# A change to a kernel

A Trainium2 kernel in raw Bass. Each change is traced through the code before it is run; then its result is given, and at the end why.

## The inputs

From the reference program:

~~~python
D_MODEL = 2048
BATCH = 1
SEQ = 512
DEPTH = 1
CHUNK = 64
Q_BLOCK = 128
EPS = 1e-6
ATT_HEADS = 8
ATT_KV_HEADS = 2
HEAD_DIM = 128
ATT_WIDTH = ATT_HEADS * HEAD_DIM
KV_WIDTH = ATT_KV_HEADS * HEAD_DIM
IDX_HEADS = 16
IDX_DIM = 64
INDEX_TOPK = 256
ROPE_THETA = 500000.0
ROPE_FRACTION = 4
SSM_GROUP_CH = 16
SSM_GROUPS = 32
SSM_WIDTH = SSM_GROUPS * SSM_GROUP_CH
SSM_STATE = 64
DT_MIN = 0.001
DT_MAX = 0.1
N_BRANCH = 2
SPLITS = (ATT_WIDTH, KV_WIDTH, KV_WIDTH, ATT_WIDTH,
          IDX_HEADS * IDX_DIM, IDX_DIM, IDX_HEADS,
          SSM_WIDTH, SSM_WIDTH,
          N_BRANCH * D_MODEL)
IN_WIDTH = sum(SPLITS)
kernel_name = "hybrid_dsa_s5_gated_merge"
_drawn_inputs = setup_inputs
def setup_inputs(seed: int = 0) -> dict:
    key = jax.random.key(seed)
    ks = jax.random.split(key, 20)
    f32 = jnp.float32
    def nrm(k, shape, scale):
        return jax.random.normal(k, shape, f32) * scale
    x = jax.random.normal(ks[0], (BATCH, SEQ, D_MODEL), f32)
    offset = jax.random.randint(ks[1], (BATCH, 1), 0, 4096, dtype=jnp.int32)
    positions = offset + jnp.arange(SEQ, dtype=jnp.int32)[None, :]
    g_norm = 1.0 + nrm(ks[2], (DEPTH, D_MODEL), 0.01)
    w_in = nrm(ks[3], (DEPTH, D_MODEL, IN_WIDTH), D_MODEL ** -0.5)
    b_merge = nrm(ks[4], (DEPTH, N_BRANCH * D_MODEL), 0.01)
    a_re = -0.5 + nrm(ks[5], (DEPTH, SSM_GROUPS, SSM_STATE), 0.01)
    a_im = (math.pi * jnp.arange(SSM_STATE, dtype=f32))[None, None, :] + nrm(ks[6], (DEPTH, SSM_GROUPS, SSM_STATE), 0.01)
    log_dt = jax.random.uniform(ks[7], (DEPTH, SSM_GROUPS), f32, math.log(DT_MIN), math.log(DT_MAX))
    ssm_b_re = nrm(ks[8], (DEPTH, SSM_GROUPS, SSM_STATE, SSM_GROUP_CH), (2 * SSM_GROUP_CH) ** -0.5)
    ssm_b_im = nrm(ks[9], (DEPTH, SSM_GROUPS, SSM_STATE, SSM_GROUP_CH), (2 * SSM_GROUP_CH) ** -0.5)
    ssm_c_re = nrm(ks[10], (DEPTH, SSM_GROUPS, SSM_GROUP_CH, SSM_STATE), SSM_STATE ** -0.5)
    ssm_c_im = nrm(ks[11], (DEPTH, SSM_GROUPS, SSM_GROUP_CH, SSM_STATE), SSM_STATE ** -0.5)
    ssm_d = nrm(ks[12], (DEPTH, SSM_GROUPS, SSM_GROUP_CH), 1.0)
    w_glu = nrm(ks[13], (DEPTH, SSM_WIDTH, SSM_WIDTH), SSM_WIDTH ** -0.5)
    b_glu = nrm(ks[14], (DEPTH, SSM_WIDTH), 0.01)
    w_att_out = nrm(ks[15], (DEPTH, ATT_WIDTH, D_MODEL), ATT_WIDTH ** -0.5)
    w_ssm_out = nrm(ks[16], (DEPTH, SSM_WIDTH, D_MODEL), SSM_WIDTH ** -0.5)
    w_out = nrm(ks[17], (DEPTH, D_MODEL, D_MODEL), D_MODEL ** -0.5)
    g_final = 1.0 + nrm(ks[18], (D_MODEL,), 0.01)
    return {"x": x, "positions": positions, "g_norm": g_norm, "w_in": w_in, "b_merge": b_merge,
            "a_re": a_re, "a_im": a_im, "log_dt": log_dt, "ssm_b_re": ssm_b_re, "ssm_b_im": ssm_b_im,
            "ssm_c_re": ssm_c_re, "ssm_c_im": ssm_c_im, "ssm_d": ssm_d, "w_glu": w_glu, "b_glu": b_glu,
            "w_att_out": w_att_out, "w_ssm_out": w_ssm_out, "w_out": w_out, "g_final": g_final}
def setup_inputs(seed=0):
    import zlib
    import numpy as np
    out = dict(_drawn_inputs(seed))
    spreads = {}
    factors = {'g_norm': 8.0,
     'b_merge': 42.529,
     'a_re': 64.0,
     'a_im': 48.168,
     'log_dt': 49.48,
     'ssm_b_re': 64.0,
     'ssm_b_im': 64.0,
     'ssm_c_re': 64.0,
     'ssm_c_im': 64.0,
     'b_glu': 64.0,
     'g_final': 32.297}
    for name, (base, spread) in spreads.items():
        noise = np.random.default_rng([zlib.crc32(name.encode()), seed]).standard_normal(out[name].shape)
        drawn = base * np.exp(spread * noise) if base else spread * noise
        out[name] = __import__('jax').numpy.asarray(drawn.astype(out[name].dtype))
    for name, factor in factors.items():
        out[name] = (out[name] * factor).astype(out[name].dtype)
    return out
~~~

## The kernel

This version passes the check below. Parts that the changes do not touch are left out, as marked.

~~~python
from contextlib import ExitStack
import concourse.bass as bass
import numpy as np
from concourse import mybir
F32 = mybir.dt.float32
F32R = mybir.dt.float32r
I32 = mybir.dt.int32
ALU = mybir.AluOpType
ACT = mybir.ActivationFunctionType
AX_X = mybir.AxisListType.X
P = 128
SEQ = 512
D = 2048
TOK = SEQ // P
KD = D // P
EPS = 1e-6
HEADS, KV_HEADS, HD = 8, 2, 128
ATT_W, KV_W = HEADS * HD, KV_HEADS * HD
IDX_HEADS, IDX_DIM, TOPK, CHUNK = 16, 64, 128, 64
THETA = 500000.0
GROUPS, GCH, STATE = 32, 16, 64
SSM_W = GROUPS * GCH
PAIRS = GROUPS // 2
QUADS = PAIRS // 4
WIDTHS = (ATT_W, KV_W, KV_W, ATT_W, IDX_HEADS * IDX_DIM, IDX_DIM, IDX_HEADS, SSM_W, SSM_W, 2 * D)
COL_Q, COL_K, COL_V, COL_AG, COL_QI, COL_KI, COL_WI, COL_U, COL_SG, COL_MERGE = (
    int(c) for c in np.cumsum((0,) + WIDTHS[:-1]))
W_BLOCKS = ((COL_QI, 8), (COL_K, 2), (COL_V, 2), (COL_Q, 8), (COL_AG, 8), (COL_U, 4), (COL_SG, 4), (COL_MERGE, 32))
W_TILE = {col + P * i: n for n, (col, i) in enumerate((c, i) for c, m in W_BLOCKS for i in range(m))}
HALF = D // 2
UNIT = 2048
SLOTS = 3
# ... lines 33 to 36 left out
PI = float(np.pi)
INV_2PI = float(1.0 / (2.0 * np.pi))
TILES = PAIRS // 2
# ... lines 40 to 54 stand in the diff
for _name, _n, _k in SEGMENTS:
    UNIT0[_name], TILE0[_name] = _u, _t
    _u, _t = _u + _n, _t + _n * _k
ITEMS_PER_UNIT = 4
LAG = 4
EARLY_ITEMS = 2
WARM = 4
# ... lines 62 to 67 stand in the diff
def quarter_at(n):
    half, run, k = step_at(n)
    return half * 7 * HALF_K + (3 * k, 3 * HALF_K + 2 * k, 5 * HALF_K + 2 * k)[run]
# ... lines 71 to 77 left out
    for _ in range(3):
# ... lines 79 to 83 left out
def constants():
    row = np.arange(P)
    freq = np.zeros((P, 4), np.float32)
    for dim, first, rows in ((IDX_DIM, 0, row[0:16]), (IDX_DIM, IDX_DIM, row[64:80]), (HD, 32, row[32:64])):
# ... lines 88 to 93 left out
    parity = (row[:, None] // GCH) % 2 == (row[None, :] // STATE)
# ... lines 95 to 104 left out
            "w_tiles": np.stack([w_in[:, :, col:col + P] for col in cols]),
            "x_fm": np.ascontiguousarray(given["x"][0].T.reshape(KD, P, SEQ).transpose(1, 0, 2)),
            "params": np.ascontiguousarray(np.concatenate(params, axis=1))}
def hybrid_kernel(nc, x, positions, b_re, b_im, c_re, c_im, w_glu, w_att_out, w_ssm_out, w_out, g_final,
# ... lines 109 to 111 left out
    w_glu_v = w_glu[0].rearrange("(k p) n -> p k n", p=P)
    w_out_v = w_out[0].rearrange("(k p) n -> p k n", p=P)
# ... lines 114 to 119 stand in the diff
        def region(size):
            at = cursor[0]
            cursor[0] += size
            return at
# ... lines 124 to 131 stand in the diff
        w_hi = at("w_hi", region(8 * KB * SLOTS), [SLOTS, UNIT], F32R)
        uT_at = region(8 * KB)
        uT = at("uT", uT_at, [QUADS, SEQ])
        ident = at("ident", region(KB // 2), [P])
        cols = at("cols", region(32), [4])
        g_cols = at("g_cols", region(160), [40])
        small = at("small", region(960), [240])
        row = at("row", region(2 * KB), [SEQ])
        ones = at("ones", region(KB // 2), [P])
        ang = at("ang", region(4 * KB), [2, SEQ])
# ... lines 142 to 148 left out
        def take(name, shape, dt=F32):
            size = int(np.prod(shape)) * 4
            here = o[0]
# ... lines 152 to 168 left out
        ya = at("ya", r1, [KD, SEQ])
        r2 = region(32 * KB)
# ... lines 171 to 185 left out
        parity = at("parity", o[0], [P])
# ... lines 187 to 191 left out
        y_raw = take("y_raw", [2, HALVES])
        u_turn = take("u_turn", [2, HALVES])
        assert o[0] <= r2 + 16 * KB
        gate_s = at("gate_s", r2, [QUADS, SEQ])
# ... lines 196 to 201 stand in the diff
        r3 = region(16 * KB)
        square = at("square", r3 + 8 * KB, [D])
        o[0] = r3
# ... lines 205 to 207 left out
        assert o[0] + 9 * KB <= r3 + 16 * KB
        probs = take("probs", [3, SEQ])
        assert o[0] <= r3 + 16 * KB
        a_lo = at("a_lo", r3, [HEADS, SEQ], F32R)
# ... lines 212 to 217 stand in the diff
        assert o[0] <= r3 + 16 * KB
        r4 = region(4 * KB)
        gate = at("gate", r4, [2, SEQ])
# ... lines 221 to 227 left out
        wide = [ctx.enter_context(nc.psum_tensor(f"banks{2 * i}", [P, 2, 512], F32)) for i in range(4)]
        banks = [wide[i // 2][:, i % 2, :] for i in range(8)]
        stream_bank, pair_bank, turn_bank, sum_bank = banks[0:2], banks[2:4], banks[4:6], banks[6:8]
        def sem(name):
            return ctx.enter_context(nc.semaphore(name))
        raw_loaded = [sem(f"raw_loaded{i}") for i in range(SLOTS)]
        high_done, split_done = sem("high_done"), sem("split_done")
        tile_done, tile_free = sem("tile_done"), sem("tile_free")
# ... lines 236 to 259 left out
        u_moved, y_moved = ([sem(f"{n}{i}") for i in range(2)] for n in ("u_moved", "y_moved"))
        y_copied = sem("y_copied")
        bu_done, bu_used, x_ready, y_done, gelu_done = (
            sem(n) for n in ("bu_done", "bu_used", "x_ready", "y_done", "gelu_done"))
        gate_ready, gate_used = sem("gate_ready"), sem("gate_used")
        s_ready, g_ready, m_high, m_low = sem("s_ready"), sem("g_ready"), sem("m_high"), sem("m_low")
        bank_taken, squares_done, final_done, stored = (sem(n) for n in ("bank_taken", "squares_done", "final_done", "stored"))
        scale_ready, final_rest_done, first_squared, first_scaled = (sem(n) for n in ("scale_ready", "final_rest_done", "first_squared", "first_scaled"))
        gf_loaded = sem("gf_loaded")
        res_loaded = [sem(f"res_loaded{half}") for half in range(2)]
        q_loaded = [sem(f"q_loaded{i}") for i in range(8)]
# ... lines 271 to 276 stand in the diff
            for name, n, k in reversed(SEGMENTS):
                if u >= UNIT0[name]:
                    return TILE0[name] + (u - UNIT0[name] + 1) * k
            return 0
        def q_parts(h):
            i = h // 2
            return q_even[:, i, :] if h % 2 == 0 else q_odd_a[:, i, :] if i < 2 else q_odd_b[:, i - 2, :]
# ... lines 284 to 293 stand in the diff
        SPLIT_ORDER = [(0, k) for k in range(5)] + [which for n in sorted(SPLIT_AT) for which in SPLIT_AT[n]]
        LAST_TOKENS = (2, 3, 0, 1)
        a_banks, b_banks, c_banks, d_banks = banks[0:2], banks[2:4], banks[4:6], banks[6:8]
# ... lines 297 to 320 left out
        def _(sp):
            def raw(slot, k):
                return w_raw[:, slot, :].rearrange("p (k n) -> p k n", k=k)
            def load(u, k, source):
                if u >= SLOTS:
                    sp.wait_ge(tile_done, tiles_through(u - SLOTS))
                sp.dma_start(raw(u % SLOTS, k), source).then_inc(raw_loaded[u % SLOTS], 16)
            def w_in_cols(col):
                return w_tiles[W_TILE[col]]
# ... lines 330 to 339 left out
            first = raw(1, KD)
# ... lines 341 to 356 left out
            def turn_u(T):
                i, a = T // 2, T % 2
                if T >= 2:
                    sp.wait_ge(y_done, 4 * T - 4)
                else:
                    sp.wait_ge(tile_done, TILE0["merge0"])
                    sp.wait_ge(u_scaled, QUADS)
                for b in range(2):
                    for par_ in range(2):
                        sp.dma_start(u_turn[64 * b + 32 * par_:64 * b + 32 * par_ + 32, T % 2, :],
                                     uT[64 * a + 32 * b:64 * a + 32 * b + 32, i, par_ * HALVES:(par_ + 1) * HALVES]
# ... lines 368 to 373 stand in the diff
                if n >= 6 and n % 2 == 0 and n // 2 <= TILES:
                    turn_u(n // 2 - 1)
            load(UNIT0["glu"], 4, w_glu_v)
            for i, u in enumerate(units("merge1_first")):
# ... lines 378 to 385 stand in the diff
                g = quarter_at(n)
                for g_ in range(g + first, min(g + end, RING)):
                    slot = (RING_START + g_) % RING // 4
                    sp.wait_ge(tile_done, tiles_through(LAST_UNIT - SLOTS + (slot - LAST_UNIT) % SLOTS))
                if g + end > RING:
                    sp.wait_ge(q_done, max(free_at[h - RING] for h in range(max(g + first, RING), g + end)))
                if which or run == 1:
                    source = w_sums[half, k, :, 2 * run:2 * run + 2, :].rearrange("p i n -> p (i n)")
                else:
                    source = w_out_v[:, k + HALF_K * (run == 2), half * HALF:half * HALF + 512 * (end - first)]
# ... lines 396 to 417 left out
        def _(pool):
# ... lines 419 to 430 left out
            pool.dma_start(g_cols[:, 0:36], params[:, 64:100]).then_inc(late_params_loaded, 16)
            pool.dma_start(small[:, D_COL:D_COL + TILES], params[:, 100:108]).then_inc(late_params_loaded, 16)
            behind = [UNIT0["attgate"]]
            def gates_through(last):
                for u in range(behind[0], min(last, UNIT0["attgate"] + 5) + 1):
                    i = u - UNIT0["attgate"]
                    if i < 6:
                        pool.wait_ge(row_ready, 1)
                        pool.wait_ge(tile_free, TILE0["attgate"] + i + 1)
                        pool.tensor_tensor(gate_a[:, i, :], gate_a[:, i, :], row[:, :], ALU.mult).then_inc(a_gate_scaled, 1)
# ... lines 441 to 446 stand in the diff
                    t2, t1, t4, t3 = (w_sums[half, k0:k0 + 4, :, i, :] for i in range(4))
# ... lines 448 to 463 stand in the diff
                n = len(terms)
                for j, (wh, wl, k) in enumerate(terms):
                    nc.tensor.matmul(out_ap, wh, x_hi[k], start=(j == 0), stop=False)
                    nc.tensor.matmul(out_ap, wh, x_lo[k], start=False, stop=False)
                    last = nc.tensor.matmul(out_ap, wl, x_hi[k], start=False, stop=(j == n - 1))
                    if between and j < n - 1:
                        between(j)
                return last
            def wait_split(u):
# ... lines 473 to 475 left out
                    pe.wait_ge(first_split, 1)
                else:
# ... lines 478 to 499 stand in the diff
            width = IDX_DIM + IDX_HEADS
            kidx_out = stream_bank[0][0:width, :]
# ... lines 502 to 507 left out
            pe.wait_ge(high_done, 1)
            for k in range(KD):
                wh = w_hi[:, 0, k * width:(k + 1) * width]
# ... lines 511 to 630 left out
            def bu_of(T):
# ... lines 632 to 637 left out
                for r, b in ((0, 0), (0, 1), (1, 0), (1, 1)):
                    rows = slice(64 * b, 64 * b + 64)
# ... lines 640 to 657 left out
            for n in range(PAIRS + QUADS):
# ... lines 659 to 661 left out
                if n % 2 == 1 and 1 <= n // 2 <= TILES:
                    y_of(n // 2 - 1)
# ... lines 664 to 676 stand in the diff
                nc.tensor.matmul(bank[:, :], m_hi, lo_ring[:, w], start=False, stop=False)
                nc.tensor.matmul(bank[:, :], m_lo, hi_ring[:, w], start=False, stop=(k == HALF_K - 1)).then_inc(q_done, 1)
# ... lines 679 to 682 left out
            def first_run(n, part, tb):
                half, _, k = step_at(n)
                this, that = columns(tb)
                hi, lo = sums12(k)
# ... lines 687 to 693 left out
            def second_run(n, part, tb):
                half, _, k = step_at(n)
                this, that = columns(tb)
                row = HALF_K + k
# ... lines 698 to 705 left out
            def third_run(n, part, tb):
                half, _, k = step_at(n)
                this, that = columns(tb)
                row = HALF_K + k
# ... lines 710 to 746 left out
        def _(act):
            count = [0]
            def link(ins):
                count[0] += 1
                ins.then_inc(a_step, 1)
                act.wait_ge(a_step, count[0])
# ... lines 753 to 762 stand in the diff
                act.wait_ge(tile_done, t + 1)
                nc.scalar.activation(dst, src, func, **kw).then_inc(tile_free, 1)
# ... lines 765 to 774 left out
            for i, source in enumerate((first_raw, raw_loaded[1])):
                here = slice(i * UNIT // 2, (i + 1) * UNIT // 2)
# ... lines 777 to 989 left out
            def merge1_gate(j):
                act.wait_ge(tile_free, merge1_tile(j) + 1)
                nc.scalar.activation(gate[:, j % 2, :], gate[:, j % 2, :], ACT.Sigmoid,
                                     bias=g_cols[:, 16 + MERGE_ORDER[j]:17 + MERGE_ORDER[j]]).then_inc(gate_ready, 1)
            def high_of_first(k):
                act.wait_ge(sums_made, 2 * k + 2)
                nc.scalar.activation(ya_r[:, k, HALVES:SEQ], ya[:, k, 0:HALVES], ACT.Copy)
                nc.scalar.activation(sums12(k)[0], yb[:, k, :], ACT.Copy).then_inc(m_high, 1)
            def high_of_second(k):
                row = HALF_K + k
                nc.scalar.activation(act_hi[:, row, :], ya[:, row, :], ACT.Copy)
                nc.scalar.activation(act_lo[:, k, :], yb[:, row, :], ACT.Copy).then_inc(m_high, 1)
            def high_of_quarters(n):
                for which in range(len(parts_at(n))):
# ... lines 1004 to 1029 stand in the diff
                act.wait_ge(first_scaled, 2 * TOK)
                nc.scalar.activation(res[:, t, 0:HALF], res[:, t, 0:HALF], ACT.Copy, scale=small[:, 188 + t:189 + t]
                                     ).then_inc(final_done, 1)
# ... lines 1033 to 1077 left out
        def _(dve):
            v = nc.vector
            count = [0]
            def link(ins):
                count[0] += 1
                ins.then_inc(v_step, 1)
                dve.wait_ge(v_step, count[0])
# ... lines 1085 to 1093 stand in the diff
            def rounded(out_ap, in_ap, factor):
                link(v.tensor_scalar(out_ap, in_ap, factor, ROUND, ALU.mult, ALU.add))
                link(v.tensor_scalar(out_ap, out_ap, ROUND, None, ALU.subtract))
# ... lines 1097 to 1114 left out
            n_el = KD * (IDX_DIM + IDX_HEADS)
# ... lines 1116 to 1123 left out
            for i in range(2):
                here = slice(i * UNIT // 2, (i + 1) * UNIT // 2)
# ... lines 1126 to 1183 left out
            for i in range(8):
# ... lines 1185 to 1191 left out
                for h in (2 * i, 2 * i + 1):
# ... lines 1193 to 1195 left out
                    last = v.tensor_tensor(q_parts(h)[low], raw[high], q_parts(h)[high].bitcast(F32), ALU.subtract)
# ... lines 1197 to 1336 left out
            last = v.tensor_tensor(c_nat[:, 1, :, :], c_nat[:, 1, :, :], par_b, ALU.mult)
# ... lines 1338 to 1366 left out
            for T in range(TILES):
                last = v.scalar_tensor_tensor(direct[:, T, :], ident[:, :], small[:, D_COL + T:D_COL + T + 1], direct[:, T, :], ALU.mult, ALU.add)
# ... lines 1369 to 1466 left out
            low_through(UNIT0["glu"])
            scale_s_gate(3)
            low_through(UNIT0["glu"] + 1)
# ... lines 1470 to 1475 stand in the diff
            low_through(UNIT0["merge1_first"] + 1)
            for k in range(QUADS):
                split_s(k, g_ready)
            def scale_late_gate(j):
                t = merge1_tile(j)
# ... lines 1481 to 1491 stand in the diff
                v.tensor_tensor(s3, a21, a11, ALU.subtract)
                link(v.tensor_tensor(s1, a21, a22, ALU.subtract))
                v.tensor_tensor(s2, a11, s1, ALU.subtract).then_inc(sums_made, 1)
                dve.wait_ge(sums_made, 2 * k + 1)
                v.tensor_tensor(s4, a12, s2, ALU.subtract).then_inc(sums_made, 1)
            def low_of_first(k):
                hi, lo = sums12(k)
                dve.wait_ge(m_high, SPLIT_ORDER.index((0, k)) + 1)
                v.tensor_tensor(ya_r[:, k, 0:HALVES], ya[:, k, 0:HALVES], ya_r[:, k, HALVES:SEQ].bitcast(F32), ALU.subtract)
                v.tensor_tensor(lo, yb[:, k, :], hi.bitcast(F32), ALU.subtract).then_inc(m_low, 1)
            def low_of_second(k):
                row = HALF_K + k
                dve.wait_ge(sums_made, 2 * k + 2)
                dve.wait_ge(m_high, SPLIT_ORDER.index((1, k)) + 1)
                v.tensor_tensor(ya_r[:, row, :], ya[:, row, :], act_hi[:, row, :].bitcast(F32), ALU.subtract)
                v.tensor_tensor(act_lo[:, row, :], yb[:, row, :], act_lo[:, k, :].bitcast(F32), ALU.subtract).then_inc(m_low, 1)
            def low_of_quarters(n):
                for which in range(len(parts_at(n))):
                    part = ring(n, *parts_at(n)[which])
                    dve.wait_ge(q_high, group_at(n) + which + 1)
                    v.tensor_tensor(lo_ring[:, part], raw_ring[:, part], hi_ring[:, part].bitcast(F32), ALU.subtract).then_inc(q_split, 1)
# ... lines 1513 to 1538 stand in the diff
            def mix(half):
                n = 3 * HALF_K * half + HALF_K - 1
                if half:
                    dve.wait_ge(shared_added, 8)
                for tb in range(2):
                    dve.wait_ge(q_done, done_at(n, 1, tb))
                    dve.wait_ge(p1_saved, 2 * half + tb + 1)
                    v.tensor_tensor(u2[:, tb, :], b_banks[tb][:, :], kept1[:, tb, :], ALU.subtract).then_inc(u2_made, 1)
# ... lines 1547 to 1636 left out
~~~

## The check

Each version is built for the chip and then run in the instruction-level simulator with its race detector on. The run must end, and the outputs must be finite and agree with the reference within bounds. A version can fail by a data race, a semaphore race, a deadlock, NaN or inf, wrong values, a read of memory that it has not written, or a refusal by the build. The simulator fills memory that was never written with NaN and refuses most reads of bytes that still belong to an earlier tile.

## Change 1, to the kernel above

~~~diff
--- before.py
+++ after.py
@@ -40,15 +40,16 @@
 HALVES = SEQ // 2
 BASE = 16
 X_CHUNKS = ((0, 1), (1, 2), (2, 4), (4, 8), (8, 12), (12, 14), (14, 15), (15, 16))
+SPAIRS = 4
 SEGMENTS = [("kidx", 1, 1), ("qidx", 8, 1), ("k", 2, 1), ("v", 2, 1), ("q", 8, 1), ("attgate", 8, 1), ("u", 4, 1),
             ("attout", 8, 2), ("merge0", 16, 1), ("ssmgate", 4, 1), ("glu", 1, 4), ("merge1_first", 2, 1),
-            ("ssmout", 4, 4), ("merge1", 14, 1), ("out", 0, 1)]
+            ("ssmout", 4, 4), ("merge1_s", 7 * SPAIRS // 2, 2), ("merge1", 14 - 2 * SPAIRS, 1), ("out", 0, 1)]
 EARLY = 2
 HALF_K = KD // 2
-MERGE_ORDER = [0, 1, HALF_K, HALF_K + 1] + [k + HALF_K * i for k in range(2, HALF_K) for i in range(2)]
+MERGE_ORDER = [k + HALF_K * i for k in range(HALF_K) for i in range(2)]
 RING = 4 * SLOTS
-RING_START = 6
 SUM_STEPS = 32
+M_STEPS = 8 * SPAIRS // 2
 PER_UNIT = {name: k for name, _, k in SEGMENTS}
 UNIT0, TILE0 = {}, {}
 _u = _t = 0
@@ -62,6 +63,26 @@
 POOL_UNITS = (23, 24)
 ATT_STEPS = {("attgate", 6): range(0, 5), ("attgate", 7): range(5, 10),
              ("u", 0): range(10, 18), ("u", 1): range(18, 27), ("u", 2): range(27, 35)}
+RING_START = (4 * UNIT0["out"] + 2) % RING
+LATE = EARLY + 2 * SPAIRS
+SUMS_AT = {10: (0, 1, 2), 11: (3, 4, 5), 13: (6,), 15: (7,)}
+FIRST_AT = {12: (0, 1), 13: (2,), 14: (3,)}
+S_FIRST, S_END, S_TILE = UNIT0["merge1_s"], UNIT0["merge1"], TILE0["merge1_s"]
+PRODUCTS = [[(i, p) for p in ((1, 2, 4, 6, 5, 7) if i == 0 else (1, 6, 7, 2, 5, 4, 3))] for i in range(SPAIRS)]
+PRODUCTS[1].insert(3, (0, 3))
+PRODUCTS = [p for pair in PRODUCTS for p in pair]
+EVICT_AT = {(i, p): [(i, c) for c in cs] for i in range(SPAIRS) for p, cs in
+            (((6, ("u2",)), (5, ("u4", "c11")), (7, ("u3", "c22", "c21")), (3, ("c12",))) if i == 0 else
+             ((6, ("u2",)), (7, ("u3",)), (2, ("c11",)), (5, ("u4", "c22")), (4, ("c21",)), (3, ("c12",))))}
+EVICTED = [e for p in PRODUCTS for e in EVICT_AT.get(p, ())]
+def plain(u):
+    return u - (S_END - S_FIRST if u >= S_END else 0)
+def loads_of_slot(u):
+    return sum(v % SLOTS == u % SLOTS and not S_FIRST <= v < S_END for v in range(u + 1))
+def evicted(i, name):
+    return S_TILE + EVICTED.index((i, name)) + 1
+def product_done(i, p):
+    return S_TILE + PRODUCTS.index((i, p)) + 1
 def step_at(n):
     half, run, k = n // (3 * HALF_K), n // HALF_K % 3, n % HALF_K
     return half, run, k
@@ -114,6 +135,10 @@
     x_v = x[0].rearrange("(t p) d -> t p d", p=P)
     out_v = out[0].rearrange("(t p) d -> t p d", p=P)
     w_sums = nc.dram_tensor("w_sums", (2, HALF_K, P, 4, 512), F32).ap()
+    m_sums = nc.dram_tensor("m_sums", (SPAIRS, P, 4, HALF_K, P), F32).ap()
+    kept_y = nc.dram_tensor("kept_y", (KD, P, SEQ), F32).ap()
+    kept_a = nc.dram_tensor("kept_a", (2, P, HALF_K, SEQ // 2), F32).ap()
+    m_tile0 = W_TILE[COL_MERGE + D]
     with ExitStack() as ctx:
         base = -(-nc.sbuf_base // 32) * 32
         cursor = [base]
@@ -124,8 +149,9 @@
         def at(name, offset, shape, dt=F32):
             return nc.alloc_sbuf_tensor_at(name, [P] + shape, dt, offset=offset)
         KB = 1024
-        act_hi = at("act_hi", region(32 * KB), [KD, SEQ], F32R)
-        act_lo = at("act_lo", region(32 * KB), [KD, SEQ], F32R)
+        act_at = region(64 * KB)
+        act_hi, act_lo = at("act_hi", act_at, [KD, SEQ], F32R), at("act_lo", act_at + 32 * KB, [KD, SEQ], F32R)
+        act_hi_raw = at("act_hi_raw", act_at, [KD, SEQ])
         w_at = region(8 * KB * SLOTS)
         w_raw = at("w_raw", w_at, [SLOTS, UNIT])
         w_lo = at("w_lo", w_at, [SLOTS, UNIT], F32R)
@@ -196,6 +222,16 @@
         gate_glu = at("gate_glu", r2 + 8 * KB, [QUADS, SEQ])
         yb = at("yb", r2, [KD, SEQ])
         res = at("res", r2, [TOK, D])
+        half_block = [HALF_K, HALVES]
+        s2_raw, s2_lo, s2_hi = at("s2_raw", r2, half_block), at("s2_lo", r2, half_block, F32R), at("s2_hi", r2 + 8 * KB, half_block, F32R)
+        s1_raw, s1_lo, s1_hi = (at("s1_raw", r2 + 16 * KB, half_block), at("s1_lo", r2 + 16 * KB, half_block, F32R),
+                                at("s1_hi", r2 + 24 * KB, half_block, F32R))
+        a11_hi, a12_hi, a21_hi, a22_hi = (act_hi[:, HALF_K * j:HALF_K * (j + 1), HALVES * i:HALVES * (i + 1)] for i in range(2) for j in range(2))
+        a11_lo, a12_lo, a21_lo, a22_lo = (act_lo[:, HALF_K * j:HALF_K * (j + 1), HALVES * i:HALVES * (i + 1)] for i in range(2) for j in range(2))
+        s3_hi, s3_lo = a21_lo, a21_hi
+        s3_raw = act_hi_raw[:, 0:HALF_K, HALVES:SEQ]
+        y_back = uT
+        k1, u2_, u3_, u4_ = (ang[:, i // 2, HALVES * (i % 2):HALVES * (i % 2 + 1)] for i in range(4))
         square_out = at("square_out", r1, [3, SEQ])
         ya_r = at("ya_r", r1, [KD, SEQ], F32R)
         u2, u4 = at("u2", uT_at, [2, SEQ]), at("u4", uT_at + 4 * KB, [2, SEQ])
@@ -212,6 +248,7 @@
         s_hi = at("s_hi", r3, [QUADS, SEQ], F32R)
         s_lo = at("s_lo", r3 + 8 * KB, [QUADS, SEQ], F32R)
         g_last = at("g_last", r3, [D])
+        s4_raw, s4_lo, s4_hi = at("s4_raw", r3, half_block), at("s4_lo", r3, half_block, F32R), at("s4_hi", r3 + 8 * KB, half_block, F32R)
         o[0] = r3
         prod = take("prod", [4, 2 * HALVES])
         x_ri = take("x_ri", [2, 2, HALVES + 1])
@@ -271,6 +308,11 @@
         sums_made, w_summed, q_high, q_split, q_done = (sem(n) for n in ("sums_made", "w_summed", "q_high", "q_split", "q_done"))
         p1_saved, u2_made, u4_made, shared_added, part_ready = (
             sem(n) for n in ("p1_saved", "u2_made", "u4_made", "shared_added", "part_ready"))
+        m_summed, a_kept, a_back, sum_raw, sum_high, sum_split, k1_ready, gate_scaled = (
+            sem(n) for n in ("m_summed", "a_kept", "a_back", "sum_raw", "sum_high", "sum_split", "k1_ready", "gate_scaled"))
+        block_loaded = [sem(f"block_loaded{i}") for i in range(2 * SLOTS)]
+        block_high, block_split = sem("block_high"), sem("block_split")
+        y_kept, y_loaded = ([sem(f"{n}{i}") for i in range(QUADS)] for n in ("y_kept", "y_loaded"))
         kidx_raw, nmax_ready, bc_loaded = (sem(n) for n in ("kidx_raw", "nmax_ready", "bc_loaded"))
         block = ctx.enter_context(nc.Block())
         def tiles_through(u):
@@ -284,10 +326,18 @@
         def q_slot(i):
             return (q_raw if i % 4 < 2 else ang)[:, i % 2, 0:SEQ - P]
         def merge1_tile(j):
-            return TILE0["merge1_first"] + j if j < EARLY else TILE0["merge1"] + j - EARLY
+            return TILE0["merge1_first"] + j if j < EARLY else TILE0["merge1"] + j - LATE
         def units(name):
             n = dict((s, c) for s, c, _ in SEGMENTS)[name]
             return range(UNIT0[name], UNIT0[name] + n)
+        def block_at(b):
+            return (S_FIRST + b // 2) % SLOTS, slice(b % 2 * UNIT // 2, (b % 2 + 1) * UNIT // 2)
+        def bank_of(i, p):
+            return banks[(PRODUCTS.index((i, p)) + 2) % 8][:, 0:HALVES]
+        def taken(b):
+            i, p = PRODUCTS[b]
+            return max(evicted(i, c) for c in {1: ("u2", "c11"), 2: ("c11",), 3: ("c12",), 4: ("c21",), 5: ("u4", "c22"),
+                                               6: ("u2",), 7: ("u3",)}[p])
         LAST_UNIT = UNIT0["out"]
         BLOCKS = 6 * HALF_K
         SPLIT_AT = {2: [(0, 5), (0, 6)], 3: [(0, 7)], 4: [(1, 0), (1, 1)], 5: [(1, 2), (1, 3)], 6: [(1, 4), (1, 5)], 7: [(1, 6), (1, 7)]}
@@ -368,6 +418,9 @@
                                      ).then_inc(u_moved[T % 2], 16)
             for n, u in enumerate([*units("merge0"), *units("ssmgate")]):
                 load(u, KD, w_in_cols(COL_MERGE + P * n if n < KD else COL_SG + P * (n - KD)))
+                if n == 8:
+                    for i, a in enumerate((a21_hi, a21_lo)):
+                        sp.dma_start(kept_a[i], a.bitcast(F32)).then_inc(a_kept, 16)
                 if n == 2:
                     turn_u(0)
                     turn_u(1)
@@ -378,8 +431,22 @@
                 load(u, KD, w_in_cols(COL_MERGE + D + P * MERGE_ORDER[i]))
             for i, u in enumerate(units("ssmout")):
                 load(u, 4, w_ssm_v[:, :, SSM_W * i:SSM_W * (i + 1)])
+            sp.wait_ge(m_summed, 16 * M_STEPS)
+            for b, (i, p) in enumerate(PRODUCTS):
+                slot, here = block_at(b)
+                sp.wait_ge(tile_done, tiles_through(S_FIRST - SLOTS + b // 2) if b < 2 * SLOTS else S_TILE + b - 2 * SLOTS + 1)
+                if p <= 3:
+                    tile, rows = m_tile0 + 1 + i + HALF_K * (p == 3), slice(HALF_K * (p > 1), HALF_K * (p > 1) + HALF_K)
+                    source = w_tiles[tile][:, rows, :]
+                else:
+                    source = m_sums[i, :, {5: 0, 6: 1, 7: 2, 4: 3}[p]]
+                sp.dma_start(w_raw[:, slot, here].rearrange("p (k n) -> p k n", k=HALF_K), source).then_inc(block_loaded[b % (2 * SLOTS)], 16)
             for i, u in enumerate(units("merge1")):
-                load(u, KD, w_in_cols(COL_MERGE + D + P * MERGE_ORDER[EARLY + i]))
+                load(u, KD, w_in_cols(COL_MERGE + D + P * MERGE_ORDER[LATE + i]))
+                if i == 0:
+                    sp.wait_ge(tile_done, product_done(SPAIRS - 1, 7))
+                    for n, a in enumerate((a21_hi, a21_lo)):
+                        sp.dma_start(a.bitcast(F32), kept_a[n]).then_inc(a_back, 16)
             def load_part(n, which):
                 half, run, k = step_at(n)
                 first, end = parts_at(n)[which]
@@ -441,6 +508,22 @@
                     if u + 2 in POOL_UNITS:
                         low_on_pool(u + 2)
                 behind[0] = max(behind[0], last + 1)
+            m_step = [0]
+            def merge_sums():
+                group, n = divmod(m_step[0], 8)
+                i0 = 2 * group
+                first, second = m_tile0 + 1 + i0, m_tile0 + 1 + i0 + HALF_K
+                b11, b12, b21, b22 = (w_tiles[tile:tile + 2, :, HALF_K * i:HALF_K * (i + 1), :] for i in range(2) for tile in (first, second))
+                t1, t2, t3, t4 = (m_sums[i0:i0 + 2, :, i] for i in range(4))
+                target, source = ((t1, b12), (t3, b22), (t2, b22), (t4, b21), (t1, b11), (t3, b12), (t2, t1), (t4, t2))[n]
+                if n < 4:
+                    pool.dma_start(target, source).then_inc(m_summed, 16)
+                else:
+                    pool.wait_ge(m_summed, 16 * m_step[0])
+                    pool.dma_start(target, source, accum_op=ALU.add).then_inc(m_summed, 16)
+                m_step[0] += 1
+            def sums_unit(step):
+                return UNIT0["k"] + step * 7 // 4
             step = 0
             for half in range(2):
                 for k0 in range(0, HALF_K, 4):
@@ -448,16 +531,28 @@
                     b11, b12, b21, b22 = (w_out[0][(k0 + HALF_K * i) * P:(k0 + 4 + HALF_K * i) * P, half * HALF + 512 * j:half * HALF + 512 * j + 512]
                                           .rearrange("(k p) n -> k p n", p=P) for i in range(2) for j in range(2))
                     for target, source in ((t1, b12), (t3, b22), (t2, b22), (t4, b21)):
-                        gates_through(UNIT0["k"] + 2 * step)
-                        pool.wait_ge(tile_done, tiles_through(UNIT0["k"] + 2 * step))
+                        gates_through(sums_unit(step))
+                        pool.wait_ge(tile_done, tiles_through(sums_unit(step)))
+                        for _ in range(M_STEPS // 8 - 1 if SUM_STEPS - 10 <= step else 1 if step >= SUM_STEPS - 18 else 0):
+                            if m_step[0] < M_STEPS:
+                                merge_sums()
                         pool.dma_start(target, source).then_inc(w_summed, 16)
                         step += 1
                     for target, source in ((t1, b11), (t3, b12), (t2, t1), (t4, t2)):
-                        gates_through(UNIT0["k"] + 2 * step)
-                        pool.wait_ge(tile_done, tiles_through(UNIT0["k"] + 2 * step))
+                        gates_through(sums_unit(step))
+                        pool.wait_ge(tile_done, tiles_through(sums_unit(step)))
+                        for _ in range(M_STEPS // 8 - 1 if SUM_STEPS - 10 <= step else 1 if step >= SUM_STEPS - 18 else 0):
+                            if m_step[0] < M_STEPS:
+                                merge_sums()
                         pool.wait_ge(w_summed, 16 * step)
                         pool.dma_start(target, source, accum_op=ALU.add).then_inc(w_summed, 16)
                         step += 1
+            for kept in y_kept:
+                pool.wait_ge(kept, 16 * KD // QUADS)
+            for j in range(KD):
+                if j >= QUADS:
+                    pool.wait_ge(gate_used, KD + j - QUADS + 1)
+                pool.dma_start(y_back[:, j % QUADS, :], kept_y[MERGE_ORDER[j]]).then_inc(y_loaded[j % QUADS], 16)
         @block.tensor
         def _(pe):
             def product(out_ap, terms, x_hi, x_lo, between):
@@ -478,22 +573,22 @@
                     if u in POOL_UNITS:
                         pe.wait_ge(pool_split, POOL_UNITS.index(u) + 1)
                     else:
-                        pe.wait_ge(split_done, u - 1 - sum(p < u for p in POOL_UNITS))
+                        pe.wait_ge(split_done, plain(u) - 1 - sum(p < u for p in POOL_UNITS))
             h_hi = [act_hi[:, k, :] for k in range(KD)]
             h_lo = [act_lo[:, k, :] for k in range(KD)]
             def project(name, x_hi, x_lo, k_n):
                 per = dict((s, c) for s, _, c in SEGMENTS)[name]
                 n_el = per * P
-                def body(u, i, between=None):
+                def body(u, i, between=None, order=range(k_n)):
                     slot = u % SLOTS
                     wait_split(u)
                     for m in range(per):
                         t = (i * per) + (TILE0[name] + m)
                         parity = t % 2
                         if t >= 2:
-                            pe.wait_ge(tile_free, t - 1)
+                            pe.wait_ge(tile_free, t - 1 if t != TILE0["merge1"] else taken(max(b for b in range(len(PRODUCTS)) if (b + 2) % 8 == parity)))
                         terms = [(w_hi[:, slot, k * n_el + m * P:k * n_el + (m + 1) * P],
-                                  w_lo[:, slot, k * n_el + m * P:k * n_el + (m + 1) * P], k) for k in range(k_n)]
+                                  w_lo[:, slot, k * n_el + m * P:k * n_el + (m + 1) * P], k) for k in order]
                         out_ap = stream_bank[parity][:, 0:x_hi[0].shape[-1]]
                         product(out_ap, terms, x_hi, x_lo, between).then_inc(tile_done, 1)
                 return body
@@ -664,13 +759,30 @@
                 project(name, h_hi, h_lo, KD)(UNIT0[name] + i, i)
             sh, sl = [s_hi[:, k, :] for k in range(4)], [s_lo[:, k, :] for k in range(4)]
             pe.wait_ge(s_ready, 4)
-            for name, hi, lo, k_n in (("glu", sh, sl, 4), ("merge1_first", h_hi, h_lo, KD), ("ssmout", sh, sl, 4),
-                                      ("merge1", h_hi, h_lo, KD)):
+            for name, hi, lo, k_n in (("glu", sh, sl, 4), ("merge1_first", h_hi, h_lo, KD), ("ssmout", sh, sl, 4)):
                 if name == "ssmout":
                     pe.wait_ge(g_ready, 4)
                 unit = project(name, hi, lo, k_n)
                 for i, u in enumerate(units(name)):
                     unit(u, i)
+            moving = {1: (a11_hi, a11_lo), 2: (a12_hi, a12_lo), 3: (s4_hi, s4_lo), 4: (a22_hi, a22_lo), 5: (s1_hi, s1_lo),
+                      6: (s2_hi, s2_lo), 7: (s3_hi, s3_lo)}
+            for b, (i, p) in enumerate(PRODUCTS):
+                slot, here = block_at(b)
+                pe.wait_ge(block_split, b + 1)
+                if p in (3, 5, 6, 7):
+                    pe.wait_ge(sum_split, {5: 1, 6: 2, 7: 3, 3: 4}[p])
+                if b >= 6:
+                    pe.wait_ge(tile_free, taken(b - 8) if b >= 8 else S_TILE)
+                wh, wl = (w[:, slot, here].rearrange("p (k n) -> p k n", k=HALF_K) for w in (w_hi, w_lo))
+                x_hi, x_lo = ([x[:, k, :] for k in range(HALF_K)] for x in moving[p])
+                product(bank_of(i, p), [(wh[:, k, :], wl[:, k, :], k) for k in range(HALF_K)], x_hi, x_lo, None).then_inc(tile_done, 1)
+            unit = project("merge1", h_hi, h_lo, KD)
+            for i, u in enumerate(units("merge1")):
+                if i:
+                    unit(u, i)
+                else:
+                    unit(u, i, lambda n: pe.wait_ge(a_back, 32) if n == HALF_K - 1 else None, [*range(HALF_K, KD), *range(HALF_K)])
             def block_product(bank, n, part, m_hi, m_lo):
                 k, w = step_at(n)[2], ring(n, part, part + 1)
                 nc.tensor.matmul(bank[:, :], m_hi, hi_ring[:, w], start=(k == 0), stop=False)
@@ -753,10 +865,10 @@
             highs = [0]
             def high_through(u_last):
                 for u in range(highs[0], min(u_last + 1, LAST_UNIT)):
-                    if u == 1:
+                    if u == 1 or S_FIRST <= u < S_END:
                         continue
                     n_el = KD * (IDX_DIM + IDX_HEADS) if u == 0 else UNIT
-                    act.wait_ge(raw_loaded[u % SLOTS], 16 * (u // SLOTS + 1))
+                    act.wait_ge(raw_loaded[u % SLOTS], 16 * loads_of_slot(u))
                     nc.scalar.activation(w_hi[:, u % SLOTS, 0:n_el], w_raw[:, u % SLOTS, 0:n_el], ACT.Copy).then_inc(high_done, 1)
                 highs[0] = max(highs[0], u_last + 1)
             def copy_tile(t, dst, src, func=ACT.Copy, **kw):
@@ -1004,26 +1116,68 @@
                     part, j = ring(n, *parts_at(n)[which]), group_at(n) + which
                     act.wait_ge(q_loaded[j % 8], 16 * (j // 8 + 1))
                     nc.scalar.activation(hi_ring[:, part], raw_ring[:, part], ACT.Copy).then_inc(q_high, 1)
+            def high_of_sum(n):
+                raw, hi = ((s1_raw, s1_hi), (s2_raw, s2_hi), (s3_raw, s3_hi), (s4_raw, s4_hi))[n]
+                act.wait_ge(sum_raw, n + 1)
+                nc.scalar.activation(hi[:, :, :], raw[:, :, :], ACT.Copy).then_inc(sum_high, 1)
+            block_highs = [0]
+            def block_high_through(last):
+                for b in range(block_highs[0], min(last + 1, len(PRODUCTS))):
+                    slot, here = block_at(b)
+                    act.wait_ge(block_loaded[b % (2 * SLOTS)], 16 * (b // (2 * SLOTS) + 1))
+                    nc.scalar.activation(w_hi[:, slot, here], w_raw[:, slot, here], ACT.Copy).then_inc(block_high, 1)
+                block_highs[0] = max(block_highs[0], last + 1)
+            def gate_of(j):
+                act.wait_ge(gate_scaled, j - EARLY + 1)
+                nc.scalar.activation(gate[:, j % 2, :], gate[:, j % 2, :], ACT.Sigmoid,
+                                     bias=g_cols[:, 16 + MERGE_ORDER[j]:17 + MERGE_ORDER[j]]).then_inc(gate_ready, 1)
             high_through(UNIT0["glu"] + 2)
+            high_of_sum(0)
             for j in range(EARLY):
                 merge1_gate(j)
+                if j == 0:
+                    high_of_sum(1)
                 high_through(UNIT0["merge1_first"] + j + 2)
             for i in range(KD):
                 t = TILE0["ssmout"] + i
                 if i == 0:
                     act.wait_ge(tile_free, t)
-                copy_tile(t, yb[:, i, :].rearrange("p (k s) -> p s k", s=2), stream_bank[t % 2][:, :].rearrange("p (s k) -> p s k", s=2))
+                if i >= QUADS:
+                    act.wait_ge(y_kept[i % QUADS], 16 * (i // QUADS))
+                copy_tile(t, y_back[:, i % QUADS, :].rearrange("p (k s) -> p s k", s=2), stream_bank[t % 2][:, :].rearrange("p (s k) -> p s k", s=2))
+                act.wait_ge(tile_free, t + 1)
+                act.dma_start(kept_y[i], y_back[:, i % QUADS, :]).then_inc(y_kept[i % QUADS], 16)
                 if i % 4 == 2:
                     high_through(UNIT0["ssmout"] + i // 4 + 2)
-            for j in range(EARLY, KD):
+                if i == 8:
+                    high_of_sum(2)
+                if i in (11, 15):
+                    block_high_through(1 if i == 11 else 3)
+            block_high_through(5)
+            high_of_sum(3)
+            for b, (i, p) in enumerate(PRODUCTS):
+                block_high_through(b + 5)
+                if b == len(PRODUCTS) - 4:
+                    high_through(S_END)
+                if p == 1:
+                    act.wait_ge(tile_done, product_done(i, 1))
+                    if i:
+                        act.wait_ge(tile_free, max(evicted(i - 1, "c11"), evicted(i - 1, "u2")))
+                    nc.scalar.activation(k1, bank_of(i, 1), ACT.Copy).then_inc(k1_ready, 1)
+                for i_, name in EVICT_AT.get((i, p), ()):
+                    if name in ("c21", "c12"):
+                        gate_of(EARLY + 2 * i_ + (name == "c12"))
+            high_through(S_END + 1)
+            for j in range(LATE, KD):
                 if j == KD - 1:
                     high_of_quarters(0)
                     high_of_quarters(1)
                 merge1_gate(j)
-                high_through(UNIT0["merge1"] + j - EARLY + 2)
-                if j in (5, 7, 9, 11):
-                    high_of_first((j - 5) // 2)
-            high_of_first(4)
+                high_through(UNIT0["merge1"] + j - LATE + 2)
+                for k in FIRST_AT.get(j, ()):
+                    high_of_first(k)
+            for k in range(4, 5):
+                high_of_first(k)
             def scale_half(i):
                 t = LAST_TOKENS[i]
                 act.wait_ge(scale_ready, i + 1)
@@ -1085,9 +1239,9 @@
             lows = [2]
             def low_through(u_last):
                 for u in range(lows[0], min(u_last + 1, LAST_UNIT)):
-                    if u in POOL_UNITS:
+                    if u in POOL_UNITS or S_FIRST <= u < S_END:
                         continue
-                    dve.wait_ge(high_done, u)
+                    dve.wait_ge(high_done, plain(u))
                     v.tensor_tensor(w_lo[:, u % SLOTS, :], w_raw[:, u % SLOTS, :], w_hi[:, u % SLOTS, :].bitcast(F32), ALU.subtract
                                     ).then_inc(split_done, 1)
                 lows[0] = max(lows[0], u_last + 1)
@@ -1470,6 +1624,22 @@
             for k in range(QUADS):
                 dve.wait_ge(s_gate_ready, k + 1)
                 link(v.tensor_tensor(uT[:, k, :], uT[:, k, :], gate_s[:, k, :], ALU.mult))
+            def raw_sum(raw, terms):
+                for n, (a, b, op) in enumerate(terms):
+                    ins = v.tensor_tensor(raw, a, b, op)
+                    if n == len(terms) - 1:
+                        ins.then_inc(sum_raw, 1)
+                    else:
+                        link(ins)
+            def low_of_sum(n):
+                raw, hi, lo = ((s1_raw, s1_hi, s1_lo), (s2_raw, s2_hi, s2_lo), (s3_raw, s3_hi, s3_lo), (s4_raw, s4_hi, s4_lo))[n]
+                dve.wait_ge(sum_high, n + 1)
+                v.tensor_tensor(lo[:, :, :], raw[:, :, :], hi[:, :, :].bitcast(F32), ALU.subtract).then_inc(sum_split, 1)
+            def f(ap):
+                return ap.bitcast(F32)
+            raw = s1_raw[:, :, :]
+            raw_sum(raw, ((f(a21_hi), f(a22_hi), ALU.subtract), (raw, f(a21_lo), ALU.add), (raw, f(a22_lo), ALU.subtract)))
+            dve.wait_ge(sum_raw, 1)
             for k in range(QUADS):
                 dve.wait_ge(tile_free, TILE0["glu"] + k + 1)
                 link(v.tensor_tensor(uT[:, k, :], uT[:, k, :], gate_glu[:, k, :], ALU.mult))
@@ -1481,11 +1651,23 @@
                 dve.wait_ge(tile_done, t + 1)
                 dve.wait_ge(tile_free, t)
                 v.tensor_tensor(gate[:, j % 2, :], stream_bank[t % 2][:, :], row[:, :], ALU.mult).then_inc(tile_free, 1)
+            raw = s2_raw[:, :, :]
+            raw_sum(raw, ((f(a11_hi), s1_raw[:, :, :], ALU.subtract), (raw, f(a11_lo), ALU.add)))
+            dve.wait_ge(sum_raw, 2)
             dve.wait_ge(gate_used, KD)
             scale_late_gate(0)
             low_through(UNIT0["ssmout"])
+            low_of_sum(0)
             scale_late_gate(1)
             low_through(UNIT0["ssmout"] + 1)
+            low_of_sum(1)
+            low_through(UNIT0["ssmout"] + 2)
+            dve.wait_ge(a_kept, 32)
+            dve.wait_ge(tile_done, TILE0["ssmout"])
+            raw = s3_raw
+            raw_sum(raw, ((f(a21_hi), f(a11_hi), ALU.subtract), (raw, f(a21_lo), ALU.add), (raw, f(a11_lo), ALU.subtract)))
+            low_through(UNIT0["ssmout"] + 3)
+            low_of_sum(2)
             def sums_of(k):
                 a11, a21, a12, a22 = (ya[:, k + HALF_K * j, HALVES * i:HALVES * i + HALVES] for j in range(2) for i in range(2))
                 s1, s2, s3, s4 = (yb[:, k + HALF_K * j, HALVES * i:HALVES * i + HALVES] for j in range(2) for i in range(2))
@@ -1513,26 +1695,76 @@
             for t in range(TOK):
                 v.memset(small[:, 162 + 4 * t:163 + 4 * t], 0.0)
                 v.memset(small[:, 163 + 4 * t:164 + 4 * t], EPS * D).then_inc(first_scaled, 1)
-            for j in range(KD):
+            def merge_in(j):
                 k = MERGE_ORDER[j]
+                dve.wait_ge(gate_ready, KD + j + 1)
+                dve.wait_ge(y_loaded[j % QUADS], 16 * (j // QUADS + 1))
+                g_ = gate[:, j % 2, :]
+                link(v.tensor_tensor(g_, g_, y_back[:, j % QUADS, :], ALU.mult))
+                v.tensor_tensor(ya[:, k, :], ya[:, k, :], g_, ALU.add).then_inc(gate_used, 1)
+                dve.wait_ge(gate_used, KD + j + 1)
+            block_lows = [0]
+            def block_low_through(last):
+                for b in range(block_lows[0], min(last + 1, len(PRODUCTS))):
+                    slot, here = block_at(b)
+                    dve.wait_ge(block_high, b + 1)
+                    v.tensor_tensor(w_lo[:, slot, here], w_raw[:, slot, here], w_hi[:, slot, here].bitcast(F32), ALU.subtract
+                                    ).then_inc(block_split, 1)
+                block_lows[0] = max(block_lows[0], last + 1)
+            def evict(i, name):
+                g1, g2 = gate[:, 0, :], gate[:, 1, :]
+                early, late = slice(0, HALVES), slice(HALVES, SEQ)
+                out_, p, other, op = {"u2": (u2_, 6, k1, ALU.subtract), "u3": (u3_, 7, u2_, ALU.add), "u4": (u4_, 5, u2_, ALU.add),
+                                      "c11": (g1[:, early], 2, k1, ALU.add), "c21": (g1[:, late], 4, u3_, ALU.subtract),
+                                      "c22": (g2[:, late], 5, u3_, ALU.add), "c12": (g2[:, early], 3, u4_, ALU.add)}[name]
+                if name in ("u2", "c11"):
+                    dve.wait_ge(k1_ready, i + 1)
+                dve.wait_ge(tile_done, product_done(i, p))
+                v.tensor_tensor(out_, bank_of(i, p), other, op).then_inc(tile_free, 1)
+                dve.wait_ge(tile_free, evicted(i, name))
+                if name in ("c21", "c12"):
+                    g_ = (g1, g2)[name == "c12"]
+                    v.tensor_tensor(g_, g_, row[:, :], ALU.mult).then_inc(gate_scaled, 1)
+            block_low_through(3)
+            dve.wait_ge(tile_done, S_TILE)
+            dve.wait_ge(tile_free, S_TILE)
+            raw = s4_raw[:, :, :]
+            raw_sum(raw, ((f(a12_hi), f(s2_hi[:, :, :]), ALU.subtract), (raw, f(a12_lo), ALU.add), (raw, f(s2_lo[:, :, :]), ALU.subtract)))
+            block_low_through(5)
+            low_of_sum(3)
+            for b, (i, p) in enumerate(PRODUCTS):
+                if (i, p) == (0, 5):
+                    merge_in(0)
+                if (i, p) == (0, 7):
+                    merge_in(1)
+                for e in EVICT_AT.get((i, p), ()):
+                    evict(*e)
+                block_low_through(b + 4)
+                if (i, p) == (1, 1):
+                    merge_in(2)
+                if (i, p) == (1, 2):
+                    merge_in(3)
+                if i and p == 3:
+                    merge_in(EARLY + 2 * i)
+                if i >= 2 and p == 6:
+                    merge_in(EARLY + 2 * i - 1)
+                if b == len(PRODUCTS) - 3:
+                    low_through(S_END)
+            low_through(S_END + 1)
+            merge_in(LATE - 1)
+            for j in range(LATE, KD):
                 if j == KD - 1:
                     for n in range(2):
                         low_of_quarters(n)
-                if j < EARLY:
-                    dve.wait_ge(tile_free, TILE0["ssmout"] + k + 1)
-                else:
-                    scale_late_gate(j)
-                dve.wait_ge(gate_ready, KD + j + 1)
-                g_ = gate[:, j % 2, :]
-                link(v.tensor_tensor(g_, g_, yb[:, k, :], ALU.mult))
-                v.tensor_tensor(ya[:, k, :], ya[:, k, :], g_, ALU.add).then_inc(gate_used, 1)
-                if j == EARLY or j % 2 == 1 and j > EARLY:
-                    dve.wait_ge(gate_used, KD + j + 1)
-                    sums_of(j // 2 - (j == EARLY))
-                if j in (6, 8, 10, 12):
-                    low_of_first((j - 6) // 2)
-                low_through(UNIT0["merge1"] + 1 if j == EARLY - 1 else UNIT0["merge1"] + j - EARLY + 2 if j >= EARLY else 0)
-            low_of_first(4)
+                scale_late_gate(j)
+                merge_in(j)
+                for k in SUMS_AT.get(j, ()):
+                    sums_of(k)
+                for k in FIRST_AT.get(j, ()):
+                    low_of_first(k)
+                low_through(UNIT0["merge1"] + j - LATE + 2)
+            for k in range(4, 5):
+                low_of_first(k)
             def add_part(t, col, bank, op=ALU.add):
                 part = res[:, t, col:col + 512]
                 return v.tensor_tensor(part, part, bank[:, :], op)
~~~

### Trace

1. Hunks in order.
- Constants: `SPAIRS=4`, segment `merge1_s` of 14 units with 2 tiles each, `merge1` cut to 6 units, `MERGE_ORDER` interleaved, `RING_START` computed, tables `PRODUCTS`, `EVICT_AT`, `EVICTED`.
- DRAM scratch `m_sums`, `kept_y`, `kept_a`.
- SBUF views `s1..s4` in r2, r3 and act_hi/act_lo; `y_back` on `uT`; `k1,u2_,u3_,u4_` on `ang`.
- New semaphores, `block_at`, `bank_of`, `taken`.
- SP: `kept_a` save, block loads, `a_back` restore.
- Pool: `merge_sums`, `y_back` reloads.
- PE: 28 half-size products, first merge1 unit reordered.
- ACT and DVE: sum splits, block splits, evictions, `merge_in`.

2. Numbering. Units: merge1_first 62, ssmout 64, merge1_s 68, merge1 82, out 88. Tiles: 73, 75, 91, 119. `RING_START=(352+2)%12=6`, the removed constant. The last loaded unit 87 has slot 0, as the former 81 had. `PRODUCTS` has 28 entries: pair 0 at 0..5, pair 1 at 6..13 with (0,3) at 9, then 14..20 and 21..27. `EVICTED` has seven per pair, 28, so tile_done and tile_free both reach 119. Agreed.

3. Algebra: does the sign pattern hold? s1=a21-a22, s2=a11-s1, s3=a21-a11, s4=a12-s2; t1=b11+b12, t3=b12+b22, t2=b22+t1, t4=b21+t2. With the contraction's second half and the second column negated, Winograd's form gives u2=p6-p1, u3=u2+p7, u4=u2+p5, c11=p1+p2, c22=u3+p5, c12=u4+p3, c21=p4-u3. `evict` computes `bank op other`, so c21 is bank minus u3_. Each entry matches. The b21 source is the first tile's rows 8:16 (p=2) and b22 the second tile's (p=3). `m_sums` indices 0,1,2,3 hold t1,t2,t3,t4, matching `{5:0,6:1,7:2,4:3}`.

4. `merge_sums`: 16 steps. Calls: one at each of steps 14..21 and `M_STEPS//8-1=1` at 22..31, 18 opportunities. The last is issued at step 29, after unit 59. Each accumulate waits `16*m_step`, the full sum, so no accumulating DMA overlaps another on its bytes, a hazard the Trainium skill's "DMA: Bandwidth & Descriptors" warns of. SP waits 256 before any block. Closed.

5. Are a21 bytes overwritten too early? `s3_raw` is a21_hi's storage. DVE waits `a_kept,32` (both saves) and tile_done 75, after merge1_first's last read. ACT writes s3_hi over a21_lo after `sum_raw` 3, at which point a21_lo has been added. DVE then puts s3_lo over the raw. Restoration waits `product_done(3,7)`, index 23, the last reader of s3. The first merge1 unit uses k=8..15, then `between(7)` waits a_back 32 before k=0. Later units follow on the PE queue. The restore writes through `bitcast(F32)`, so it does not cast, and the bits saved were already F32R values.

6. s1/s2/s4 storage. s1_raw at r2+16K is clear of gate_s and gate_glu (the first 16K). s2_raw replaces gate_s after its multiply is linked; s2_hi replaces gate_glu after `sum_raw` 2, behind the linked multiplies. s2 reads s1_raw before `low_of_sum(0)` overwrites it. s4_raw replaces s_hi after `tile_done` 91, when ssmout is done. Earlier tenants of r2+16K and the load of g_last stand in omitted lines; no printed line contradicts their order. s4 reads s2_lo, written by the same engine. Between them lie linked sums, and tile_done 91 depends on split_done for unit 67, incremented after that write. Closed.

7. y path. ACT writes y_back slot i%4; for i>=4 it waits `y_kept[i%4]` at 16*(i//4); each copy's DMA waits tile_free t+1. uT's earlier content is read before g_ready, which PE awaits before ssmout. Pool waits all four at 64, then reloads in MERGE_ORDER, holding j>=4 until merge_in(j-4) has incremented gate_used. One DMA per slot is in flight.

8. Banks. Product b is in bank (b+2)%8: b=0 bank 2, b=6 bank 0, b=7 bank 1. b=6,7 wait tile_free 91, so ssmout's banks are evacuated. b=8 waits taken(0)=c11 of pair 0, evicted at index 4; b=14 waits c11 of pair 1, at index 10; b=27 waits taken(19)=c21 of pair 2, at 19. ACT's read of a p1 bank precedes u2 through k1_ready. First merge1 tile 119 has parity 1: the latest b is 23, u3 of pair 3. Tile 120 waits tile_free 119, all evictions. No bank conflict.

9. Temporaries. k1 is rewritten after evicted c11 and u2 of the previous pair. u4_ of pair 0 is read at index 9 and rewritten at 11. g1: merge_in(0) before c11 at index 4; merge_in(2) at 6 before c11 at 10; merge_in(4) at 13 before 17. g2: merge_in(1) before c22 at 5; merge_in(3) at 10 before 11; merge_in(5) at 15 before 18; merge_in(7) at 22 before 25. gate_scaled follows j=2,3,4,..., matching gate_of.

10. Does the schedule block? ACT at b needs block b+5 loaded, hence product b-1; that needs block_split b, made by DVE at trip b-5 or by the opening `block_low_through(5)`. DVE at b needs block_high b+5, which ACT gives at trip b-1 or b. DVE merge_in(3) at 10 needs gate_of(3), ACT trip 9. merge_in(6) at 20 needs ACT trip 19. merge_in(8) at 27 needs trip 26. Unit 82's load waits tile_done 115 (24 products); ACT takes it at trip 24 and DVE at 25. Unit 83 waits 117, after SP's product-23 wait. Earlier, ACT's high 66 and 67 come at ssmout i=2 and 6; DVE's s3 comes before low 67, so high_of_sum(2) at i=8 is fed. Blocks 0,1 need eight ssmout tiles and are awaited at i=11. No cycle.

11. Counts: loads_of_slot skips the block units; high_done for unit 82 is 1+66+1=68=plain(82). wait_split uses plain likewise. Block loads use six semaphores, one load in flight each; the wait at b is 16*(b//6+1).

12. Tail: sums_of(0..2) at j=10 use rows merged by j<=5; k=5 at j=11 needs j=10,11; k=7 at 15. Overwriting yb follows tile_done 120, after all products. high_of_first(0,1) at 12 needs sums 0,1 from j=10, and SPLIT_ORDER stays sequential.

13. Weighing: no printed line gives a certain fault. The riskiest new access is the overwrite of a21 by s3, closed by `dve.wait_ge(a_kept, 32)`, `tile_done` 75 and PE's `a_back` wait. What remains is the unseen tenants of r2/r3 and a builder check on the DMA-restored F32R operand, on which the Trainium skill does not say. The forecast is a pass.

Verdict before the run: it passes the check (chance of passing: 77 in 100).

### Result

The version passed the check.

## Why change 1 passed

A near version read memory that it had not written, or went out of bounds:

~~~text
RuntimeError: Attempt to read data for sbuf tensor act_hi_raw_51 (id: 8) accessed memory that's potentially conflicting with
  - act_hi_49 (line 150, 
~~~

From that version to this one (the hunks that bear on the fault; 3 others are left out):

~~~diff
--- before.py
+++ after.py
@@ -152,5 +152,5 @@
         act_at = region(64 * KB)
         act_hi, act_lo = at("act_hi", act_at, [KD, SEQ], F32R), at("act_lo", act_at + 32 * KB, [KD, SEQ], F32R)
-        act_hi_raw, act_lo_raw = at("act_hi_raw", act_at, [KD, SEQ]), at("act_lo_raw", act_at + 32 * KB, [KD, SEQ])
+        act_hi_raw = at("act_hi_raw", act_at, [KD, SEQ])
         w_at = region(8 * KB * SLOTS)
         w_raw = at("w_raw", w_at, [SLOTS, UNIT])
@@ -230,5 +230,5 @@
         a11_lo, a12_lo, a21_lo, a22_lo = (act_lo[:, HALF_K * j:HALF_K * (j + 1), HALVES * i:HALVES * (i + 1)] for i in range(2) for j in range(2))
         s3_hi, s3_lo = a21_lo, a21_hi
-        s3_raw, a21_lo_raw = act_hi_raw[:, 0:HALF_K, HALVES:SEQ], act_lo_raw[:, 0:HALF_K, HALVES:SEQ]
+        s3_raw = act_hi_raw[:, 0:HALF_K, HALVES:SEQ]
         y_back = uT
         k1, u2_, u3_, u4_ = (ang[:, i // 2, HALVES * (i % 2):HALVES * (i % 2 + 1)] for i in range(4))
@@ -444,6 +446,6 @@
                 if i == 0:
                     sp.wait_ge(tile_done, product_done(SPAIRS - 1, 7))
-                    for n, a in enumerate((s3_raw, a21_lo_raw)):
-                        sp.dma_start(a, kept_a[n]).then_inc(a_back, 16)
+                    for n, a in enumerate((a21_hi, a21_lo)):
+                        sp.dma_start(a.bitcast(F32), kept_a[n]).then_inc(a_back, 16)
             def load_part(n, which):
                 half, run, k = step_at(n)
@@ -1666,5 +1666,5 @@
             dve.wait_ge(tile_done, TILE0["ssmout"])
             raw = s3_raw
-            raw_sum(raw, ((raw, f(a11_hi), ALU.subtract), (raw, f(a21_lo), ALU.add), (raw, f(a11_lo), ALU.subtract)))
+            raw_sum(raw, ((f(a21_hi), f(a11_hi), ALU.subtract), (raw, f(a21_lo), ALU.add), (raw, f(a11_lo), ALU.subtract)))
             low_through(UNIT0["ssmout"] + 3)
             low_of_sum(2)
~~~

It most easily breaks where s3 is formed in place, over a21's high half. `act_hi_raw` and `act_hi` share `act_at`, and `s3_raw` covers the bytes of `a21_hi`, which were written under the name `act_hi`. The first term of the sum reads `f(a21_hi)`, the name that wrote them. It writes `s3_raw`, and only later terms read `raw`, by then written under `act_hi_raw`.

The near version's first term read `raw` itself, so `act_hi_raw` was read while its bytes belonged to `act_hi`. The message names that direction: a read for `act_hi_raw` conflicting with `act_hi`. It is cut off, so the exact instruction is likely, not certain: the first term of `raw_sum`. The deciding rule comes from the check's statement and the message: bytes that still belong to an earlier tile may, for most reads, not be read under another name.

The restore follows the same rule. It now writes `a.bitcast(F32)` of `a21_hi` and `a21_lo`, the names PE reads, where the near version wrote through the raw aliases. The near version's error names the other direction, so whether its restore would also have been refused is not shown.

Order is held separately: `dve.wait_ge(a_kept, 32)` and the wait on `tile_done` 75 precede the overwrite, `product_done(SPAIRS - 1, 7)` precedes the restore, and PE's `a_back` wait at 32 precedes rows 0 to 7.

On a chip. No chip run of this version is shown, and a pass in the simulator leaves that open.

The trace in hindsight. The forecast was right. Step 5 decided it for ordering: save, overwrite, last reader at index 23, restore, PE wait. It did not test under which name the first s3 term reads the bytes, the point on which the near version failed; it noted only that the restore goes through `bitcast(F32)`. Step 6 rested on left-out lines for the earlier tenants of r2+16K and the load of g_last. The pass settles that doubt for the checker, and also step 13's doubt that the build might reject the restored F32R operand.

To carry over. When a change forms a sum in place through a second name for the same SBUF bytes, check that the first read uses the name that wrote them, and that a restore writes under the name later read.
